# A change to a kernel

A Trainium2 kernel in raw Bass. Each change is traced through the code before it is run; then its result is given, and at the end why.

## The inputs

From the reference program:

~~~python
D_MODEL = 1024
BATCH = 1
SEQ = 1024
DEPTH = 2
GRID_W = 64
CTX_LEN = 256
Q_BLOCK = 128
ROPE_BASE = 10000.0
RMS_EPS = 1e-6
LN_EPS = 1e-5
MLA_HEADS = 8
MLA_Q_LORA = 384
MLA_KV_LORA = 256
MLA_NOPE = 64
MLA_ROPE = 32
MLA_V = 64
MLA_QK = MLA_NOPE + MLA_ROPE
MLA_SCALE = MLA_QK ** -0.5
HEAD_DIM = 64
GQA_HEADS = 8
GQA_KV_HEADS = 2
GQA_GROUP = GQA_HEADS // GQA_KV_HEADS
GQA_SCALE = HEAD_DIM ** -0.5
MIX_WIDTH = MLA_HEADS * MLA_V + GQA_HEADS * HEAD_DIM
IN_SPLITS = (MLA_Q_LORA,
             MLA_Q_LORA + MLA_KV_LORA,
             MLA_Q_LORA + MLA_KV_LORA + MLA_ROPE,
             MLA_Q_LORA + MLA_KV_LORA + MLA_ROPE + GQA_HEADS * HEAD_DIM,
             MLA_Q_LORA + MLA_KV_LORA + MLA_ROPE + (GQA_HEADS + GQA_KV_HEADS) * HEAD_DIM)
IN_COLS = MLA_Q_LORA + MLA_KV_LORA + MLA_ROPE + (GQA_HEADS + 2 * GQA_KV_HEADS) * HEAD_DIM
N_GROUPS = 4
EXPERTS_PER_GROUP = 8
N_EXPERTS = N_GROUPS * EXPERTS_PER_GROUP
TOP_K = 2
D_FF_EXPERT = 512
MOE_BLOCK = 128
def setup_inputs(seed: int = 0) -> dict:
    key = jax.random.key(seed)
    ks = jax.random.split(key, 26)
    f32 = jnp.float32
    L, D = DEPTH, D_MODEL
    def nrm(k, shape, scale):
        return jax.random.normal(k, shape, f32) * scale
    return {
        "x": nrm(ks[0], (BATCH, SEQ, D), 1.0),
        "c": nrm(ks[1], (BATCH, D), 1.0),
        "ctx": nrm(ks[2], (BATCH, CTX_LEN, D), 1.0),
        "c_ctx": nrm(ks[3], (D,), 1.0),
        "w_ada": nrm(ks[4], (L, D, 6 * D), D ** -0.5),
        "b_ada": nrm(ks[5], (L, 6 * D), 0.02),
        "w_in": nrm(ks[6], (L, D, IN_COLS), D ** -0.5),
        "g_q_a": 1.0 + nrm(ks[7], (L, MLA_Q_LORA), 0.02),
        "w_q_b": nrm(ks[8], (L, MLA_Q_LORA, MLA_HEADS * MLA_QK), MLA_Q_LORA ** -0.5),
        "g_kv_a": 1.0 + nrm(ks[9], (L, MLA_KV_LORA), 0.02),
        "w_kv_b": nrm(ks[10], (L, MLA_KV_LORA, MLA_HEADS * (MLA_NOPE + MLA_V)), MLA_KV_LORA ** -0.5),
        "g_gqa_q": 1.0 + nrm(ks[11], (L, HEAD_DIM), 0.02),
        "g_gqa_k": 1.0 + nrm(ks[12], (L, HEAD_DIM), 0.02),
        "w_o": nrm(ks[13], (L, MIX_WIDTH, D), MIX_WIDTH ** -0.5 * BETA),
        "ln1_g": 1.0 + nrm(ks[14], (L, D), 0.02),
        "ln1_b": nrm(ks[15], (L, D), 0.02),
        "w_router_grp": nrm(ks[16], (L, D, N_GROUPS), D ** -0.5),
        "b_router_grp": nrm(ks[17], (L, N_GROUPS), 0.01),
        "w_router_exp": nrm(ks[18], (L, D, N_EXPERTS), D ** -0.5),
        "b_router_exp": nrm(ks[19], (L, N_EXPERTS), 0.01),
        "w_gate": nrm(ks[20], (L, N_EXPERTS, D, D_FF_EXPERT), D ** -0.5),
        "w_up": nrm(ks[21], (L, N_EXPERTS, D, D_FF_EXPERT), D ** -0.5),
        "w_down": nrm(ks[22], (L, N_EXPERTS, D_FF_EXPERT, D), D_FF_EXPERT ** -0.5 * BETA),
        "ln2_g": 1.0 + nrm(ks[23], (L, D), 0.02),
        "ln2_b": nrm(ks[24], (L, D), 0.02),
    }
def setup_inputs(seed=0):
    import zlib
    import numpy as np
    out = dict(_drawn_inputs(seed))
    spreads = {}
    factors = {'ctx': 4.284,
     'g_q_a': 8.0,
     'g_kv_a': 8.0,
     'g_gqa_q': 8.0,
     'g_gqa_k': 8.0,
     'b_router_grp': 8.0,
     'b_router_exp': 6.266}
    for name, (base, spread) in spreads.items():
        noise = np.random.default_rng([zlib.crc32(name.encode()), seed]).standard_normal(out[name].shape)
        drawn = base * np.exp(spread * noise) if base else spread * noise
        out[name] = __import__('jax').numpy.asarray(drawn.astype(out[name].dtype))
    for name, factor in factors.items():
        out[name] = (out[name] * factor).astype(out[name].dtype)
    return out
~~~

## The kernel

This version passes the check below. Parts that the changes do not touch are left out, as marked.

~~~python
import numpy as np
import concourse.bass as bass
from concourse import mybir
from contextlib import ExitStack, contextmanager
F32 = mybir.dt.float32
I32 = mybir.dt.int32
F32R = mybir.dt.float32r
ALU = mybir.AluOpType
ACT = mybir.ActivationFunctionType
AX = mybir.AxisListType
P = 128
D = 1024
SEQ = 1024
CTX = 256
DEPTH = 2
KC = D // P
CT = CTX // P
LT = SEQ // P
NT = CT + LT
# ... lines 20 to 23 left out
H_MLA, QLORA, KVLORA, NOPE, ROPE, VD = 8, 384, 256, 64, 32, 64
QK = NOPE + ROPE
MLA_SCALE = QK ** -0.5
H_GQA, H_KV, HD = 8, 2, 64
# ... lines 28 to 33 left out
Z_ALL = Z_V + H_KV * HD
# ... lines 35 to 42 left out
NJ = NB + NB % 2 + 2
FAR = 1 << 20
class Chain:
    def __init__(self, eng, sem):
        self.eng, self.sem, self.base, self.n = eng, sem, 0, 0
    def start(self, base):
        self.base, self.n = base, 0
    def step(self, ins):
        ins.then_inc(self.sem, 1)
        self.n += 1
        return self.base + self.n
    def link(self, ins):
        self.eng.wait_ge(self.sem, self.step(ins) + 1)
# ... lines 56 to 66 left out
def projections(nc, A, S, C, R, layer):
    last_layer = layer == DEPTH - 1
    first_layer = layer == 0
    ZW = Z_ALL // 3
    with ExitStack() as cx:
# ... lines 72 to 74 left out
        def sem(name, start=1):
            return new_semaphore(f"{name}{layer}", start)
        w_in = sb("w_in", [P, KC, Z_ALL])
        w_q = sb("w_q", [P, QLORA // P, H_MLA * QK])
        w_kv = sb("w_kv", [P, KVLORA // P, H_MLA * (NOPE + VD)])
        g_col = sb("g_col", [P, 5])
        g_row = sb("g_row", [P, G_ALL, HD])
        mod = sb("mod", [P, 2, 2, KC])
        modt = sb("modt", [P, NT, 2, KC])
        xt = sb("xt", [P, D])
        hT = sb("hT", [P, KC, P])
# ... lines 86 to 101 left out
        qT = [sb(f"qT{n}", [QK, H_MLA, P], F32R) for n in range(2)]
        kT = [sb(f"kT{n}", [QK, H_MLA, P], F32R) for n in range(2)]
        gqT = sb("gqT", [P, H_GQA, P], F32R)
        gkT = sb("gkT", [P, 2 * H_KV, P], F32R)
# ... lines 106 to 111 left out
        if first_layer:
            ad_w = sb("ad_w", [P, AD_BUF, AD_K, AD_N])
            ad_row = sb("ad_row", [P, AD_STEPS, AD_Q])
            ad_c = sb("ad_c", [P, 2, KC])
            ad_silu = sb("ad_silu", [P, KC, 32])
# ... lines 117 to 120 left out
            mod_turned, mod_taken, ad_stored = sem("mod_turned"), sem("mod_taken"), sem("ad_stored")
        else:
            cy = sb("cy", [P, TOPK, D])
            cbc = sb("cbc", [P, 4, D])
            cx_in = sb("cx_in", [P, D])
            cv = sb("cv", [P, D])
            cu = sb("cu", [P, D])
            cn = sb("cn", [P, D])
            cstats = sb("cstats", [P, 2, 6])
            cmv = sb("cmv", [P, 2])
            cveps = sb("cveps", [P, 1])
            crstd = sb("crstd", [P, 1])
# ... lines 133 to 152 stand in the diff
        def ad_piece(step, q):
            at = step * AD_N
            w = A["w_ada"][at // (6 * D)].rearrange("(p a) n -> p a n", a=KC)
# ... lines 156 to 188 stand in the diff
            def gather(t):
                pool.dma_start(cy[:, :, :], S["y_s"].rearrange("(t p k) n -> t p k n", p=P, k=TOPK)[t]).then_inc(y_loaded, 16)
            def spread(t):
                pool.wait_ge(mv_ready, t + 2)
                nc.gpsimd.tensor_tensor(cveps[:, :], cmv[:, 1:2], C["eps"][:, 15:16], ALU.add).then_inc(c_veps, 1)
                pool.wait_ge(c_veps, t + 2)
                nc.gpsimd.tensor_tensor(crstd[:, :], cveps[:, :], C["mhalf"][:, 0:1], ALU.pow).then_inc(c_scaled, 1)
                pool.wait_ge(c_scaled, t + 2)
                nc.gpsimd.tensor_scalar(cshift[:, :], cmv[:, 0:1], crstd[:, 0:1], -1.0, ALU.mult, ALU.mult).then_inc(c_rstd, 1)
            def finish(t):
                pool.wait_ge(c_normed, t + 2)
                nc.gpsimd.tensor_tensor(cn[:, :], cn[:, :], cbc[:, 2, :], ALU.mult).then_inc(c_gained, 1)
# ... lines 201 to 204 left out
                nc.gpsimd.tensor_tensor(xt[:, :], cn[:, :], cbc[:, 3, :], ALU.add).then_inc(x_ready, 1)
            if not first_layer:
                gather(0)
            if first_layer:
# ... lines 209 to 213 left out
                bias = A["b_ada"].rearrange("l n -> (l n)").rearrange("(i j n) -> j i n", j=4, n=AD_Q)
                for j in range(4):
                    pool.dma_start(ad_row[32 * j:32 * j + 2, :, :], bias[j].partition_broadcast(2)).then_inc(ad_bias, 16)
# ... lines 217 to 219 left out
            with nc.allow_non_contiguous_dma(reason="a few thousand column entries"):
                if not first_layer:
                    for s in range(2):
                        for n, part in enumerate((0, 1)):
                            o = layer * 6 * D + part * D
                            pool.dma_start(mod[:, s, n, :], S["ada"][s, o:o + D].rearrange("(a p) -> p a", p=P)).then_inc(prep, 16)
                pool.dma_start(g_col[:, 0:3], A["g_q_a"][layer].rearrange("(a p) -> p a", p=P)).then_inc(prep, 16)
                pool.dma_start(g_col[:, 3:5], A["g_kv_a"][layer].rearrange("(a p) -> p a", p=P)).then_inc(prep, 16)
            pool.dma_start(r_a[:, 0, :], A["g_gqa_q"][layer].partition_broadcast(P)).then_inc(prep, 16)
            pool.dma_start(r_a[:, 1, :], A["g_gqa_k"][layer].partition_broadcast(P)).then_inc(prep, 16)
            def norm(t):
                pool.wait_ge(norm_in, t + 2)
                pool.wait_ge(act_step, 2 * t + 3)
                nc.gpsimd.tensor_tensor(ms[:, :], ms[:, :], C["eps"][:, 0:2 + G_ALL], ALU.add).then_inc(eps_added, 1)
# ... lines 234 to 240 stand in the diff
                    spread(t)
                    finish(t)
                pool.wait_ge(y_used, 4)
                gather(3)
                spread(2)
                for t in range(1, NT):
                    norm(t - 1)
                    if t + 1 < NT:
                        finish(t + 1)
                    if t + 2 < NT:
                        pool.wait_ge(y_used, t + 4)
# ... lines 252 to 255 left out
            else:
                def ad_load(step):
                    for q in range(AD_BUF):
                        pool.wait_ge(ad_used, AD_BUF * (step - 1) + q + 2)
                        pool.dma_start(ad_w[:, q], ad_piece(step, q)).then_inc(ad_full[q], 16)
# ... lines 261 to 266 left out
        def _(act):
            def part_a1(t, g):
                act.wait_ge(t_full, g + 2)
                act.wait_ge(z_full, 3 * t + 1)
                for k in range(4):
                    ins = nc.scalar.activation(hT[:, k, :], tp[0][:, k, :], ACT.Identity,
                                               bias=modt[:, bass.ds(t, 1), 0, k:k + 1].rearrange("p a b -> p (a b)"),
                                               scale=modt[:, bass.ds(t, 1), 1, k:k + 1].rearrange("p a b -> p (a b)"))
                ins.then_inc(freed[0], 1)
            def load_x(t):
                if first_layer:
                    src = A["ctx"][0] if isinstance(t, int) and t < CT else A["x"][0]
                    at = t if isinstance(t, int) and t < CT else t - CT
                else:
                    src, at = S["x_s"], t
                act.dma_start(xt[:, :], src.rearrange("(t p) n -> t p n", p=P)[bass.ds(at, 1)]
                              .rearrange("a p n -> p (a n)")).then_inc(x_loaded, 16)
            def load_old(t):
                act.wait_ge(c_used, t + 1)
                act.dma_start(cx_in[:, :], S["x_s"].rearrange("(t p) n -> t p n", p=P)[bass.ds(t, 1)]
                              .rearrange("a p n -> p (a n)")).then_inc(old_x, 16)
            def first_y(t):
                act.wait_ge(y_loaded, 16 * (t + 1))
                act.wait_ge(y_used, t + 1)
                nc.scalar.activation(cv[:, :], cy[:, 0, :], ACT.Copy,
                                     scale=R["wt"][:, 0, bass.ds(t, 1)]).then_inc(y_first, 1)
# ... lines 293 to 296 left out
            def store_x(t):
                act.wait_ge(x_ready, t + 2)
                act.dma_start(S["x_s"].rearrange("(t p) n -> t p n", p=P)[bass.ds(t, 1)]
                              .rearrange("a p n -> p (a n)"), xt[:, :]).then_inc(x_stored, 16)
            def part_a2(t):
                act.wait_ge(z_full, 3 * t + 2)
                nc.scalar.activation(z[:, 0:ZW], zp[:, 0, 0:ZW], ACT.Copy).then_inc(z_act, 1)
# ... lines 304 to 311 left out
                nc.scalar.activation(qa[:, 0:3, :].rearrange("p a n -> p (a n)"), z[:, 0:QLORA], ACT.Copy,
                                     scale=rstd[:, 0:1])
                nc.scalar.activation(qa[:, 3:5, :].rearrange("p a n -> p (a n)"), z[:, QLORA:Z_KR], ACT.Copy,
                                     scale=rstd[:, 1:2]).then_inc(qa_ready, 1)
            def part_b1(t, g):
                act.wait_ge(t_full, g + 4)
                act.wait_ge(up_full, 4 * t + 1)
                nc.scalar.activation(qaT[:, 0:3, :], tp[0][:, 0:3, :], ACT.Copy).then_inc(freed[0], 1)
                for n in range(2):
                    act.wait_ge(up_full, 4 * t + n + 2)
                    nc.scalar.activation(q_tok[:, 4 * n:4 * n + 4, :], up[:, n, 0:4 * QK].rearrange("p (h d) -> p h d", h=4),
                                         ACT.Copy, scale=MLA_SCALE).then_inc(up_act, 1)
                act.wait_ge(up_full, 4 * t + 4)
                kv = up[:, 0, :].rearrange("p (h d) -> p h d", h=4)
                nc.scalar.activation(k_tok[:, 0:4, 0:NOPE], kv[:, :, 0:NOPE], ACT.Copy)
                act.wait_ge(q_stored, 16 * NST * t + 1)
                nc.scalar.activation(v[:, 0:4 * VD].rearrange("p (h d) -> p h d", h=4),
                                     kv[:, :, NOPE:NOPE + VD], ACT.Copy).then_inc(up_act, 1)
                act.wait_ge(dve_step, PRE + A2 + 6 + t * (A2 + B1) + 1)
                nc.scalar.activation(gq2[:, :, 0, :], g_tok[:, 0:H_GQA, :], ACT.Copy)
                nc.scalar.activation(gk2[:, 0, :, :, :], g_tok[:, H_GQA:G_ALL, :].unsqueeze(2).to_broadcast([P, H_KV, 2, HD]),
                                     ACT.Copy).then_inc(g_hi, 1)
            def part_b2(t, g):
                act.wait_ge(q_stored, 16 * NST * t + 1)
                for n, dst in enumerate((kT, kT, qT, qT)):
                    act.wait_ge(t_full, g + 5 + n + 1)
                    h0 = 4 * (n % 2)
                    nc.scalar.activation(dst[0][:, h0:h0 + 4, :], tp[n % 2][0:QK, :, :], ACT.Copy).then_inc(hi_done, 1)
                act.wait_ge(t_full, g + 10)
                nc.scalar.activation(gqT[:, 0:4, :], tp[0][:, :, :], ACT.Copy).then_inc(freed[0], 1)
                act.wait_ge(t_full, g + 12)
                nc.scalar.activation(gkT[:, 0:2, :], tp[0][:, 0:2, :], ACT.Copy).then_inc(freed[0], 1)
            if first_layer:
                with nc.allow_non_contiguous_dma(reason="two vectors in columns"):
                    act.dma_start(ad_c[:, 0, :], A["c_ctx"].rearrange("(p a) -> p a", a=KC)).then_inc(ad_small, 16)
                    act.dma_start(ad_c[:, 1, :], A["c"][0].rearrange("(p a) -> p a", a=KC)).then_inc(ad_small, 16)
            if first_layer:
                load_x(0)
# ... lines 350 to 374 stand in the diff
                load_x(1)
            else:
                for t in (1, 2):
                    first_y(t)
                    load_old(t + 1)
                    normed(t)
            def tile(t, ahead=True, load=True):
                g = 2 + TG * (t - 1)
                part_a1(t, g)
                if first_layer:
                    if load:
# ... lines 386 to 393 left out
                if not first_layer and load:
                    load_old(t + 3)
                part_b2(t - 1, g)
                if not first_layer and ahead:
                    normed(t + 2)
            if first_layer:
# ... lines 400 to 411 left out
            if not first_layer:
                act.wait_ge(x_stored, 16 * NT + 1)
        @block.vector
        def _(dve):
            ch = Chain(dve, dve_step)
            def turn(dst, src, heads, half, table, tile):
                w = 4 * half
                cos = table[:, bass.ds(tile, 1), 0, :].to_broadcast([P, heads, w])
                sin = table[:, bass.ds(tile, 1), 1, :].to_broadcast([P, heads, w])
                a, b = r_a[:, 0:heads, 0:w], r_b[:, 0:heads, 0:w]
                ch.step(nc.vector.tensor_tensor(a, src, cos, ALU.mult))
                for part in range(2):
                    for h in range(2):
                        o, i = part * 2 * half + h * half, part * 2 * half + (1 - h) * half
                        last = ch.step(nc.vector.tensor_tensor(b[:, :, o:o + half], src[:, :, i:i + half],
                                                               sin[:, :, o:o + half], ALU.mult))
                dve.wait_ge(dve_step, last + 1)
                ch.link(nc.vector.tensor_tensor(dst, a, b, ALU.add))
            def part_a1(t, g):
                dve.wait_ge(t_full, g + 3)
                dve.wait_ge(z_full, 3 * t + 1)
                for k in range(4, KC):
                    ins = nc.vector.tensor_scalar(hT[:, k, :], tp[1][:, k - 4, :],
                                                  modt[:, bass.ds(t, 1), 1, k:k + 1].rearrange("p a b -> p (a b)"),
                                                  modt[:, bass.ds(t, 1), 0, k:k + 1].rearrange("p a b -> p (a b)"),
                                                  ALU.mult, ALU.add)
                ins.then_inc(freed[1], 1)
            def part_b1(t, g, later=None):
                dve.wait_ge(t_full, g + 5)
                dve.wait_ge(up_full, 4 * t + 1)
                nc.vector.tensor_copy(qaT[:, 3:5, :], tp[1][:, 0:2, :]).then_inc(freed[1], 1)
# ... lines 443 to 445 left out
                dve.wait_ge(up_act, 3 * t + 3)
# ... lines 447 to 451 left out
                dve.wait_ge(q_stored, 16 * NST * t + 1)
                nc.vector.tensor_copy(v[:, 4 * VD:8 * VD].rearrange("p (h d) -> p h d", h=4),
                                      kv[:, :, NOPE:NOPE + VD]).then_inc(up_dve, 1)
                ch.step(nc.vector.tensor_copy(v[:, 8 * VD:10 * VD], vg[:, :]))
                dve.wait_ge(g_hi, t + 2)
# ... lines 457 to 461 left out
                if later is not None:
                    spread_of(later)
            def part_a2(t, later=None):
                for n in (1, 2):
                    dve.wait_ge(z_full, 3 * t + n + 2)
                    nc.vector.tensor_copy(z[:, n * ZW:(n + 1) * ZW], zp[:, n, 0:ZW]).then_inc(z_out, 1)
# ... lines 468 to 470 left out
                nc.vector.tensor_reduce(ms[:, 2:2 + G_ALL], sq[:, :, :], AX.X, ALU.add).then_inc(norm_in, 1)
                ch.step(nc.vector.tensor_copy(vg[:, :], z[:, Z_V:Z_ALL]))
                ch.step(nc.vector.tensor_copy(q_tok[:, H_MLA, NOPE:QK], z[:, Z_KR:Z_G]))
                if later is not None:
                    weigh(later)
                dve.wait_ge(norm_out, t + 2)
                ch.link(nc.vector.tensor_tensor(gn[:, :, :], zg,
                                                rstd[:, 2:2 + G_ALL].unsqueeze(2).to_broadcast([P, G_ALL, HD]), ALU.mult))
                ch.link(nc.vector.tensor_tensor(gn[:, :, :], gn[:, :, :], g_row[:, :, :], ALU.mult))
            def part_b2(t, g):
                dve.wait_ge(q_stored, 16 * NST * t + 1)
                for n, dst in enumerate((kT, kT, qT, qT)):
                    h0 = 4 * (n % 2)
                    dve.wait_ge(hi_done, 4 * t + n + 2)
                    nc.vector.tensor_tensor(dst[1][:, h0:h0 + 4, :], tp[n % 2][0:QK, :, :],
                                            dst[0][:, h0:h0 + 4, :].bitcast(F32), ALU.subtract).then_inc(freed[n % 2], 1)
                dve.wait_ge(t_full, g + 11)
                nc.vector.tensor_copy(gqT[:, 4:8, :], tp[1][:, :, :]).then_inc(freed[1], 1)
                dve.wait_ge(t_full, g + 13)
                nc.vector.tensor_copy(gkT[:, 2:4, :], tp[1][:, 0:2, :]).then_inc(freed[1], 1)
            def weigh(t):
                dve.wait_ge(y_first, t + 2)
                dve.wait_ge(c_normed, t + 1)
                nc.vector.scalar_tensor_tensor(cu[:, :], cy[:, 1, :], R["wt"][:, 1, bass.ds(t, 1)], cv[:, :], ALU.mult, ALU.add).then_inc(y_used, 1)
            def gated(t):
                dve.wait_ge(y_used, t + 2)
                gate = 0 if isinstance(t, int) and t < CT else 1
                nc.vector.tensor_tensor(cu[:, :], cu[:, :], cbc[:, gate, :], ALU.mult).then_inc(c_step, 1)
            def spread_of(t):
                dve.wait_ge(c_step, 3 * t + 2)
                dve.wait_ge(old_x, 16 * (t + 1))
                nc.vector.scalar_tensor_tensor(cu[:, :], cx_in[:, :], ALPHA, cu[:, :], ALU.mult, ALU.add).then_inc(c_used, 1)
                dve.wait_ge(c_used, t + 2)
                for n in range(2):
                    nc.vector.bn_stats(cstats[:, n, :], cu[:, n * 512:(n + 1) * 512]).then_inc(c_step, 1)
                dve.wait_ge(c_step, 3 * t + 4)
                nc.vector.memset(cfill[:, :], 0.0)
                nc.vector.bn_aggr(cmv[:, :], cstats[:, :, :]).then_inc(mv_ready, 1)
            def ad_take(step):
                if not first_layer:
                    return
                dve.wait_ge(ad_used, AD_BUF * (step + 1) + 1)
                row = ad_row[:, bass.ds(step, 1), :].rearrange("p a n -> p (a n)")
                nc.vector.tensor_tensor(row, adp[:, 0:AD_Q], row, ALU.add).then_inc(ad_out, 1)
            if first_layer:
                dve.wait_ge(ad_bias, 64)
                ad_take(0)
                ad_take(1)
                dve.wait_ge(mod_turned, 2)
                for s in range(2):
                    for n in range(2):
# ... lines 522 to 552 stand in the diff
                part_a1(t, g)
                part_a2(t - 1, t + 2 if ahead else None)
                assert ch.n == A2
                ad_take(t + 2)
                part_b1(t - 1, g, t + 2 if ahead else None)
                assert ch.n == A2 + B1
                part_b2(t - 1, g)
            if first_layer:
                with dve.Fori(1, NT) as t:
                    tile(t, False)
            else:
                with dve.Fori(1, NT - 2) as t:
# ... lines 565 to 567 left out
            ch.start(PRE + (NT - 1) * (A2 + B1))
# ... lines 569 to 572 left out
        def _(pe):
            ident = C["ident"]
            def bank_free(b, n):
                pe.wait_ge(freed[b], n + 1)
            def part_x(t, taken):
                if first_layer:
                    pe.wait_ge(x_loaded, 16 * (t + 1) + 1)
                else:
                    pe.wait_ge(x_ready, t + 2)
                for b in range(2):
                    bank_free(b, taken)
                    for k in range(4):
                        ins = nc.tensor.transpose(tp[b][:, k, :], xt[:, bass.ts(4 * b + k, P)], ident[:, :])
# ... lines 586 to 595 left out
            def part_z(t, n, taken=None, chunks=range(KC)):
# ... lines 597 to 604 left out
                for k in chunks:
                    ins = nc.tensor.matmul(zp[:, n, 0:ZW], hT[:, k, :], w_in[:, k, n * ZW:(n + 1) * ZW],
                                           start=(k == 0), stop=(k == KC - 1))
                if KC - 1 in chunks:
# ... lines 609 to 612 left out
            def part_up(t, taken):
                bank_free(0, taken + 1)
                HW = 4 * QK
                for n in range(2):
                    if n == 0:
                        pe.wait_ge(up_act, 3 * t + 1)
                        pe.wait_ge(up_dve, t + 1)
                    for k in range(3):
                        ins = nc.tensor.matmul(up[:, n, 0:HW], qaT[:, k, :], w_q[:, k, n * HW:(n + 1) * HW],
# ... lines 622 to 624 left out
                for n in range(2):
                    pe.wait_ge(up_act, 3 * t + n + 2)
                    for k in range(2):
                        ins = nc.tensor.matmul(up[:, n, :], qaT[:, 3 + k, :], w_kv[:, k, n * 512:(n + 1) * 512],
                                               start=(k == 0), stop=(k == 1))
                    ins.then_inc(up_full, 1)
            def part_heads(t, taken, between=None):
                pe.wait_ge(dve_step, PRE + A2 + B1 + t * (A2 + B1) + 1)
                pe.wait_ge(up_act, 3 * t + 4)
                pe.wait_ge(up_dve, t + 2)
                gg = gq2[:, :, :, :].bitcast(F32).rearrange("p h a d -> p (h a d)")
                kk = gk2[:, :, :, :, :].bitcast(F32).rearrange("p a h b d -> p (a h b d)")
                groups([[(k_tok[:, h, :], QK) for h in range(4)], [(k_tok[:, h, :], QK) for h in range(4, 8)],
                           [(q_tok[:, h, :], QK) for h in range(4)], [(q_tok[:, h, :], QK) for h in range(4, 8)],
                           [(gg[:, bass.ts(j, P)], P) for j in range(4)], [(gg[:, bass.ts(j, P)], P) for j in range(4, 8)],
                           [(kk[:, bass.ts(j, P)], P) for j in range(2)], [(kk[:, bass.ts(j, P)], P) for j in range(2, 4)]], taken, between)
            def part_ad(step):
                if not first_layer:
                    return
                pe.wait_ge(ad_out, step + 1)
                for q in range(AD_BUF):
                    pe.wait_ge(ad_full[q], 16 * (step + 1))
                    for k in range(q * AD_K, (q + 1) * AD_K):
                        for j in range(4):
                            ins = nc.tensor.matmul(adp[32 * j:32 * j + 32, 0:AD_Q], ad_silu[:, k, :],
                                                   ad_w[:, q, k % AD_K, j * AD_Q:(j + 1) * AD_Q],
                                                   start=(k == 0), stop=(k == KC - 1))
                    ins.then_inc(ad_used, 1)
            if first_layer:
                pe.wait_ge(silu_done, 2)
                part_ad(0)
                part_ad(1)
                pe.wait_ge(ad_out, 3)
                for n in range(2):
# ... lines 659 to 670 stand in the diff
                part_ad(t + 2)
                part_z(t, 0, taken)
                part_b1(t - 1, taken + 1)
                part_up(t - 1, taken + 1)
                part_z(t, 1)
                part_heads(t - 1, taken + 2, lambda k: part_z(t, 2, chunks=[k]))
            taken = 1 + 6 * (NT - 1)
            part_b1(NT - 1, taken)
            part_up(NT - 1, taken)
            part_heads(NT - 1, taken + 1)
def attention(nc, S, C, layer):
    G0 = H_MLA // 2
    first_layer = layer < DEPTH - 1
    U = []
    for pair in range(HEADS // 2):
        if first_layer:
            U.append((pair, 0, CT, CT))
        for half in range(2):
            U.append((pair, CT + half * LT // 2, LT // 2, NT))
# ... lines 690 to 695 left out
    def ahead(u, k):
# ... lines 697 to 699 left out
        if k < 6 and n + 1 < len(LATENT):
            return [(LATENT[n + 1], k + 2)] + ([(u + 1, k - 2)] if k >= 2 and U[u + 1][3] == CT else [])
# ... lines 702 to 704 left out
    def turned(u, k):
# ... lines 706 to 708 left out
        if k == 6 and n + 1 < len(LATENT):
            return ([u + 1] if U[u + 1][3] == CT else []) + [LATENT[n + 1]]
        return []
    early = [0, 1] if first_layer else [0]
# ... lines 713 to 731 left out
    with ExitStack() as cx:
# ... lines 733 to 735 left out
        def sem(n):
            return new_semaphore(f"at_{n}{layer}", 0)
# ... lines 738 to 767 left out
        def _(sp):
# ... lines 769 to 782 left out
            def load_k(pair):
                for x in range(2):
                    sp.dma_start(km[0:QK, pair % 2, x].bitcast(F32), S["k_mla"][x, :, 2 * pair:2 * pair + 2, :]).then_inc(k_loaded[pair % 2], 16)
# ... lines 786 to 792 left out
            def store(u):
                pair, t0, na, kb, nq = place(u)
                sp.wait_ge(ot_ready, u + 1)
                sp.dma_start(S["o_s"][t0:t0 + na, :, pair, :].rearrange("a p n -> p a n"), ot[:, u % 2, 0:na, :]).then_inc(o_stored[u % 2], 16)
# ... lines 797 to 803 left out
            sp.dma_start(kg[:, :, :].bitcast(F32), S["k_gqa"][:, 0:H_KV, :]).then_inc(g_loaded, 16)
            sp.dma_start(kl[0:HD, :, :].bitcast(F32), S["k_gqa"][0:HD, H_KV:2 * H_KV, :]).then_inc(g_loaded, 16)
# ... lines 806 to 926 left out
        def _(act):
# ... lines 928 to 936 left out
            def take_values(u):
# ... lines 938 to 941 left out
                nc.scalar.activation(raw[:, u % 2, 0:nq], op[:, 0:nq], ACT.Copy).then_inc(op_taken, 1)
            def take_sums(u):
                nq = U[u][2] * P
                act.wait_ge(r_full, u + 1)
                nc.scalar.activation(den[:, u % 2, 0:nq], op[:, 0:nq], ACT.Copy).then_inc(den_taken, 1)
            def take_row(v):
# ... lines 948 to 952 left out
                nc.scalar.activation(nmT[0:2 * na, n % 2, :], sc[0:2 * na, 1280:1408], ACT.Copy).then_inc(nm_out, 1)
            ones = C["ones"][:, 0:1]
            for s in range(2):
                nc.scalar.activation(km[QK:QK + 1, s, 0].rearrange("p h n -> p (h n)"),
                                     ones[QK:QK + 1, :].to_broadcast([1, 2 * NT * P]), ACT.Copy).then_inc(ones_set, 1)
            nc.scalar.activation(kl[HD:HD + 1, :, :].rearrange("p h n -> p (h n)"),
                                 ones[HD:HD + 1, :].to_broadcast([1, H_KV * NT * P]), ACT.Copy).then_inc(ones_set, 1)
# ... lines 960 to 973 left out
        def _(dve):
# ... lines 975 to 978 left out
            def accumulate(u, k):
# ... lines 980 to 990 left out
                nc.vector.tensor_tensor(out, before, pt[:, j % PT, :, 0:nq], ALU.add).then_inc(acc_done, 1)
# ... lines 992 to 1032 left out
def pool_rstd(nc, pool, C, mv, veps, rstd, mv_ready, eps_done, rstd_ready, t):
    pool.wait_ge(mv_ready, t + 2)
    nc.gpsimd.tensor_tensor(veps[:, :], mv[:, 1:2], C["eps"][:, 15:16], ALU.add).then_inc(eps_done, 1)
    pool.wait_ge(eps_done, t + 2)
    nc.gpsimd.tensor_tensor(rstd[:, :], veps[:, :], C["mhalf"][:, 0:1], ALU.pow).then_inc(rstd_ready, 1)
def mix_and_route(nc, A, S, C, LG, layer):
# ... lines 1039 to 1044 left out
    with ExitStack() as cx:
# ... lines 1046 to 1048 left out
        def sem(n, start=1):
            return new_semaphore(f"mr_{n}_{name}", start)
# ... lines 1051 to 1071 left out
        w_loaded, v_loaded, o_loaded, x_loaded = sem("w_loaded"), sem("v_loaded", 0), sem("o_loaded"), sem("x_loaded")
# ... lines 1073 to 1083 left out
        def _(sp):
            def load(t):
                sp.dma_start(ot[:, :, :], S["o_s"][bass.ds(t + first, 1)].rearrange("a p c n -> p (a c) n")).then_inc(o_loaded, 16)
            load(0)
            sp.dma_start(w_o[:, :, :], A["w_o"][layer].rearrange("(a p) n -> p a n", p=P)).then_inc(w_loaded, 16)
# ... lines 1089 to 1092 left out
        def _(pool):
            for stream in streams:
                for n, part in enumerate((2, 3, 4)):
                    c0 = layer * 6 * D + part * D
                    pool.dma_start(bc[:, stream, n, :], S["ada"][stream, c0:c0 + D].partition_broadcast(P)).then_inc(v_loaded, 16)
            pool.dma_start(ln[:, 0, :], A["ln1_g"][layer].partition_broadcast(P)).then_inc(v_loaded, 16)
            pool.dma_start(ln[:, 1, :], A["ln1_b"][layer].partition_broadcast(P)).then_inc(v_loaded, 16)
            pool.dma_start(w_r[:, :, 0:NGRP], A["w_router_grp"][layer].rearrange("(p a) n -> p a n", a=KC)).then_inc(v_loaded, 16)
            pool.dma_start(w_r[:, :, NGRP:NR], A["w_router_exp"][layer].rearrange("(p a) n -> p a n", a=KC)).then_inc(v_loaded, 16)
            pool.dma_start(b_r[:, 0:NGRP], A["b_router_grp"][layer].partition_broadcast(P)).then_inc(v_loaded, 16)
            pool.dma_start(b_r[:, NGRP:NR], A["b_router_exp"][layer].partition_broadcast(P)).then_inc(v_loaded, 16)
# ... lines 1104 to 1106 left out
        def _(act):
            def take_o(t):
                act.wait_ge(o_loaded, 16 * (t + 1) + 1)
                act.wait_ge(mix_full, 2 * t + 1)
                nc.scalar.activation(oT[:, :, :], ot[:, :, :], ACT.Copy).then_inc(o_taken, 1)
            def take_h(t):
                act.wait_ge(t_full, 2 * t + 2)
                nc.scalar.activation(hT[:, 0:4, :], tp[0][:, :, :], ACT.Copy).then_inc(t_act, 1)
            def load_x(t):
# ... lines 1116 to 1120 left out
                act.dma_start(xt[:, :], src).then_inc(x_loaded, 16)
            def store(t):
                act.wait_ge(x1_ready, t + 2)
                act.dma_start(row(S["x_s"], t), x1[:, :]).then_inc(out_stored, 16)
                act.wait_ge(h_ready, t + 2)
                act.dma_start(row(S["h_s"], t), h[:, :]).then_inc(out_stored, 16)
# ... lines 1127 to 1142 left out
        def _(pe):
# ... lines 1144 to 1166 left out
            pe.wait_ge(w_loaded, 17)
# ... lines 1168 to 1175 left out
        def _(dve):
# ... lines 1177 to 1180 left out
            def norm(t, stream):
# ... lines 1182 to 1187 left out
                dve.wait_ge(x_loaded, 16 * (t + 1) + 1)
# ... lines 1189 to 1199 left out
                nc.vector.tensor_tensor(h[:, :].rearrange("p (a q) -> p q a", a=KC), hs[:, :].rearrange("p (q a) -> p q a", a=KC),
                                        bc[:, stream, 1, :].rearrange("p (q a) -> p q a", a=KC), ALU.add).then_inc(h_ready, 1)
# ... lines 1202 to 1221 left out
def routing(nc, S, C, R, layer):
# ... lines 1223 to 1226 left out
    with ExitStack() as cx:
# ... lines 1228 to 1230 left out
        def sem(n, start=1):
            return new_semaphore(f"rt_{n}{layer}", start)
# ... lines 1233 to 1248 left out
        before = sb("before", [P, nt + 1, NE])
# ... lines 1250 to 1267 left out
        step, shifted, exps = sem("step"), sem("shifted"), sem("exps")
# ... lines 1269 to 1294 left out
        def _(dve):
# ... lines 1296 to 1327 left out
            V.tensor_tensor(before[:, nt, :], before[:, nt - 1, :], cnt[:, nt - 1, :], ALU.add).then_inc(cnt_ready, 1)
# ... lines 1329 to 1367 left out
            V.tensor_tensor(in_step[:, :, :, :], in_step[:, :, :, :],
                            T["row"][:, :, t0:NT].unsqueeze(3).to_broadcast([P, TOPK, nt, nj]), ALU.mult).then_inc(slots_ready, 1)
# ... lines 1370 to 1386 left out
def experts(nc, A, S, C, R, layer):
# ... lines 1388 to 1393 left out
    with ExitStack() as cx:
# ... lines 1395 to 1397 left out
        def sem(n, start=1):
            return new_semaphore(f"ex_{n}{layer}", start)
# ... lines 1400 to 1417 left out
        x_loaded = [sem(f"x_loaded{u}", 0) for u in range(2)]
# ... lines 1419 to 1428 left out
        def _(pool):
            def rows_in(u, b):
                pool.indirect_dma_start(xb[:, u, :], None, S["h_s"][:, :], bass.IndirectOffsetOnAxis(R["src"][:, b:b + 1], 0),
                                        bounds_check=NT * P - 1, oob_is_err=False).then_inc(x_loaded[u], 16)
# ... lines 1433 to 1457 left out
        def _(sp):
            n = filled(sp)
            for b in range(nb):
                u = b % 2
                with sp.If(b < n):
                    for p in range(PIECES):
                        sp.wait_ge(raw_full[u][p], 16 * (b // 2 + 2))
                    sp.wait_ge(x_loaded[u], 16 * (b // 2 + 2))
# ... lines 1466 to 1468 left out
        def _(pe):
            def turn_x(u, loads, k):
                if k == 0:
                    pe.wait_ge(x_loaded[u], 16 * loads)
# ... lines 1473 to 1531 left out
        def _(act):
            def take_x(b, k):
                act.wait_ge(x_turned, 2 * b + k + 2)
                nc.scalar.activation(xh[:, 4 * k:4 * k + 4, :], tx[k][:, :, :], ACT.Copy).then_inc(xh_done, 1)
            def high(u, p, loads, used):
# ... lines 1537 to 1540 left out
                nc.scalar.activation(wh[:, q], wr[:, u, p], ACT.Copy).then_inc(hi_done, 1)
            def take_h(b, k):
                act.wait_ge(h_turned, 2 * b + k + 2)
                nc.scalar.activation(hh[:, 2 * k:2 * k + 2, :], th[k][:, 0:2, :], ACT.Copy).then_inc(hh_done, 1)
            def out(b, u, m):
                act.wait_ge(y_full, 2 * b + m + 2)
                nc.scalar.activation(y[:, u, m * 512:(m + 1) * 512], yp[:, m * 512:(m + 1) * 512], ACT.Copy).then_inc(y_out, 1)
# ... lines 1548 to 1613 left out
def combine(nc, A, S, C, R, layer, out):
# ... lines 1615 to 1617 left out
    with ExitStack() as cx:
# ... lines 1619 to 1621 left out
        def sem(n, start=1):
            return new_semaphore(f"cb_{n}{layer}", start)
# ... lines 1624 to 1633 left out
        gathered, w_loaded, x_loaded = [sem(f"gathered{t}", 0) for t in range(nt)], sem("w_loaded"), sem("x_loaded")
# ... lines 1635 to 1643 left out
        def _(sp):
# ... lines 1645 to 1647 left out
            sp.dma_start(bc[:, 0, :], S["ada"][0, c0:c0 + D].partition_broadcast(P)).then_inc(w_loaded, 16)
            sp.dma_start(bc[:, 1, :], S["ada"][1, c0:c0 + D].partition_broadcast(P)).then_inc(w_loaded, 16)
            sp.dma_start(bc[:, 2, :], A["ln2_g"][layer].partition_broadcast(P)).then_inc(w_loaded, 16)
            sp.dma_start(bc[:, 3, :], A["ln2_b"][layer].partition_broadcast(P)).then_inc(w_loaded, 16)
# ... lines 1652 to 1655 left out
            with sp.Fori(0, nt) as t:
                sp.wait_ge(x_used, t + 1)
                sp.dma_start(xt[:, :], xs[bass.ds(t + t0, 1)].rearrange("a p n -> p (a n)")).then_inc(x_loaded, 16)
                sp.wait_ge(x2_ready, t + 2)
                sp.dma_start(dst[bass.ds(t, 1)].rearrange("a p n -> p (a n)"), x2[:, :]).then_inc(out_stored, 16)
            sp.wait_ge(out_stored, 16 * nt + 1)
        @block.vector
        def _(dve):
            ch = Chain(dve, steps)
            dve.wait_ge(w_loaded, 65)
            for gate, first, n in ((0, 0, CT), (1, CT, LT)):
# ... lines 1667 to 1669 left out
                for i in range(n):
# ... lines 1671 to 1679 left out
                    dve.wait_ge(x_loaded, 16 * (t + 1) + 1)
                    nc.vector.scalar_tensor_tensor(u[:, :], xt[:, :], ALPHA, u[:, :], ALU.mult, ALU.add).then_inc(x_used, 1)
# ... lines 1682 to 1691 left out
def backbone(nc, A, consts, out, stop=None):
    S = {}
    def dram(name, shape):
        S[name] = nc.dram_tensor(name, shape, F32, kind="Internal").ap()
# ... lines 1696 to 1723 left out
        for layer in range(DEPTH):
# ... lines 1725 to 1742 left out
def constants():
# ... lines 1744 to 1753 left out
    step = np.arange(NJ)
# ... lines 1755 to 1778 left out
def kernel(**inputs):
# ... lines 1780 to 1782 left out
    arrays, A, consts = {}, {}, {}
    for name in _INS:
        a = np.ascontiguousarray(inputs[name])
        arrays[f"in_{name}"] = a
        A[name] = nc.dram_tensor(f"in_{name}", a.shape, mybir.dt.from_np(a.dtype), kind="ExternalInput").ap()
    for name, a in constants().items():
        arrays[f"const_{name}"] = a
        consts[name] = nc.dram_tensor(f"const_{name}", a.shape, F32, kind="ExternalInput").ap()
# ... lines 1791 to 1794 left out
~~~

## The check

Each version is built for the chip and then run in the instruction-level simulator with its race detector on. The run must end, and the outputs must be finite and agree with the reference within bounds. A version can fail by a data race, a semaphore race, a deadlock, NaN or inf, wrong values, a read of memory that it has not written, or a refusal by the build. The simulator fills memory that was never written with NaN and refuses most reads of bytes that still belong to an earlier tile.

## Change 1, to the kernel above

~~~diff
--- before.py
+++ after.py
@@ -133,20 +133,21 @@
             cshift = sb("cshift", [P, 1])
             cfill = sb("cfill", [P, 1])
             y_loaded, rows_loaded, old_x = sem("y_loaded", 0), sem("rows_loaded", 0), sem("old_x", 0)
+            gate_loaded = sem("gate_loaded", 0)
             y_first, y_used, c_step, mv_ready = sem("y_first"), sem("y_used"), sem("c_step"), sem("mv_ready")
             c_rstd, c_normed, c_gained, x_ready, x_stored = sem("c_rstd"), sem("c_normed"), sem("c_gained"), sem("x_ready"), sem("x_stored")
             c_veps, c_scaled, c_used = sem("c_veps"), sem("c_scaled"), sem("c_used")
-        w_loaded, x_loaded = sem("w_loaded"), sem("x_loaded")
+        w_loaded, x_loaded, z_loaded = sem("w_loaded"), sem("x_loaded"), [sem(f"z_loaded{n}", 0) for n in range(3)]
         prep = sem("prep", 0)
         t_full, freed, hi_done = sem("t_full"), [sem("freed0"), sem("freed1")], sem("hi_done")
         z_full, z_out = sem("z_full"), sem("z_out")
         z_act, norm_in, norm_out, qa_ready = sem("z_act"), sem("norm_in"), sem("norm_out"), sem("qa_ready")
         up_full, up_act, up_dve = sem("up_full"), sem("up_act"), sem("up_dve")
         modt_ready, q_stored, eps_added = sem("modt_ready"), sem("q_stored"), sem("eps_added")
-        g_hi, t_loaded = sem("g_hi"), sem("t_loaded")
+        g_hi, t_loaded, modt_done = sem("g_hi"), sem("t_loaded"), sem("modt_done")
         dve_step, act_step, pool_step = sem("dve_step"), sem("act_step"), sem("pool_step")
         block = cx.enter_context(nc.Block())
-        PRE, A2, B1 = 8, 5, 16
+        PRE, A2, B1 = 7, 5, 16
         TG = 12
         NST = 7
         NPREP = 64 if first_layer else 128
@@ -156,33 +157,62 @@
             return w[:, q * AD_K:(q + 1) * AD_K, at % (6 * D):at % (6 * D) + AD_N]
         @block.sync
         def _(sp):
-            def store(t, ends=0):
-                for b in range(2):
-                    sp.wait_ge(freed[b], 1 + 6 * t + 6 - ends + 1)
-                for n in range(2):
-                    sp.dma_start(S["q_mla"][bass.ds(t, 1), n].rearrange("a p h n -> p (a h) n"),
-                                 qT[n][:, :, :].bitcast(F32)).then_inc(q_stored, 16)
-                    sp.dma_start(S["k_mla"][n, :, :, bass.ds(t * P, P)], kT[n][:, :, :].bitcast(F32)).then_inc(q_stored, 16)
-                sp.dma_start(S["q_gqa"][bass.ds(t, 1)].rearrange("a p h n -> p (a h) n"), gqT[:, :, :].bitcast(F32)).then_inc(q_stored, 16)
-                sp.dma_start(S["k_gqa"][:, :, bass.ds(t * P, P)], gkT[:, :, :].bitcast(F32)).then_inc(q_stored, 16)
+            def put_v(t):
                 sp.dma_start(S["v_s"].rearrange("(t p) n -> t p n", p=P)[bass.ds(t, 1)]
                              .rearrange("a p n -> p (a n)"), v[:, :]).then_inc(q_stored, 16)
+            def put_k(t, n):
+                sp.dma_start(S["k_mla"][n, :, :, bass.ds(t * P, P)], kT[n][:, :, :].bitcast(F32)).then_inc(q_stored, 16)
+            def put_q(t, n):
+                sp.dma_start(S["q_mla"][bass.ds(t, 1), n].rearrange("a p h n -> p (a h) n"),
+                             qT[n][:, :, :].bitcast(F32)).then_inc(q_stored, 16)
+            def put_gq(t):
+                sp.dma_start(S["q_gqa"][bass.ds(t, 1)].rearrange("a p h n -> p (a h) n"), gqT[:, :, :].bitcast(F32)).then_inc(q_stored, 16)
+            def put_gk(t):
+                sp.dma_start(S["k_gqa"][:, :, bass.ds(t * P, P)], gkT[:, :, :].bitcast(F32)).then_inc(q_stored, 16)
+            def store(t):
+                for b in range(2):
+                    sp.wait_ge(freed[b], 1 + 6 * t + 6 + 1)
+                for n in range(2):
+                    put_q(t, n)
+                    put_k(t, n)
+                put_gq(t)
+                put_gk(t)
+                put_v(t)
+            def store_last(t):
+                def both(n):
+                    for b in range(2):
+                        sp.wait_ge(freed[b], 6 * t + 2 + n)
+                sp.wait_ge(up_act, 3 * t + 4)
+                sp.wait_ge(up_dve, t + 2)
+                sp.wait_ge(dve_step, PRE + (A2 + B1) * (t + 1) + 1)
+                put_v(t)
+                both(2)
+                for n in range(2):
+                    put_k(t, n)
+                both(3)
+                for n in range(2):
+                    put_q(t, n)
+                both(4)
+                put_gq(t)
+                both(5)
+                put_gk(t)
             w = A["w_in"][layer].rearrange("(a p) n -> p a n", p=P)
+            for n in range(3):
+                sp.dma_start(w_in[:, :, n * ZW:(n + 1) * ZW], w[:, :, n * ZW:(n + 1) * ZW]).then_inc(z_loaded[n], 16)
+            sp.dma_start(w_q[:, :, :], A["w_q_b"][layer].rearrange("(a p) n -> p a n", p=P)).then_inc(w_loaded, 16)
+            sp.dma_start(w_kv[:, :, :], A["w_kv_b"][layer].rearrange("(a p) n -> p a n", p=P)).then_inc(w_loaded, 16)
             sp.dma_start(rope_mla[:, :, :, :], C["dram"]["rope_mla"]).then_inc(t_loaded, 16)
             sp.dma_start(rope_gqa[:, :, :, :], C["dram"]["rope_gqa"]).then_inc(t_loaded, 16)
-            sp.dma_start(w_in[:, :, :], w).then_inc(w_loaded, 16)
-            sp.dma_start(w_q[:, :, :], A["w_q_b"][layer].rearrange("(a p) n -> p a n", p=P)).then_inc(w_loaded, 16)
-            sp.dma_start(w_kv[:, :, :], A["w_kv_b"][layer].rearrange("(a p) n -> p a n", p=P)).then_inc(w_loaded, 16)
             store(0)
             with sp.Fori(2, NT) as t:
                 store(t - 1)
-            store(NT - 1, 1)
             if first_layer:
                 sp.wait_ge(ad_out, AD_STEPS + 1)
                 ada = S["ada"].rearrange("s (i j n) -> s i j n", j=4, n=AD_Q)
                 for j in range(4):
                     sp.dma_start(ada[:, :, j, :], ad_row[32 * j:32 * j + 2, :, :]).then_inc(ad_stored, 16)
                 sp.wait_ge(ad_stored, 65)
+            store_last(NT - 1)
             sp.wait_ge(q_stored, 16 * NST * NT + 1)
         @block.gpsimd
         def _(pool):
@@ -234,7 +264,7 @@
                 pool.wait_ge(eps_added, t + 2)
                 nc.gpsimd.tensor_tensor(rstd[:, :], ms[:, :], C["mhalf"][:, 0:2 + G_ALL], ALU.pow).then_inc(norm_out, 1)
             if not first_layer:
-                pool.wait_ge(rows_loaded, 64)
+                pool.wait_ge(rows_loaded, 32)
                 for t in range(2):
                     pool.wait_ge(y_used, t + 2)
                     gather(t + 1)
@@ -350,25 +380,24 @@
             else:
                 load_old(0)
                 o = (layer - 1) * 6 * D + 5 * D
-                act.dma_start(cbc[:, 0, :], S["ada"][0, o:o + D].partition_broadcast(P)).then_inc(rows_loaded, 16)
-                act.dma_start(cbc[:, 1, :], S["ada"][1, o:o + D].partition_broadcast(P)).then_inc(rows_loaded, 16)
+                act.dma_start(cbc[:, 0, :], S["ada"][0, o:o + D].partition_broadcast(P)).then_inc(gate_loaded, 16)
                 act.dma_start(cbc[:, 2, :], A["ln2_g"][layer - 1].partition_broadcast(P)).then_inc(rows_loaded, 16)
                 act.dma_start(cbc[:, 3, :], A["ln2_b"][layer - 1].partition_broadcast(P)).then_inc(rows_loaded, 16)
+                act.dma_start(cbc[:, 1, :], S["ada"][1, o:o + D].partition_broadcast(P)).then_inc(gate_loaded, 16)
             if first_layer:
                 act.wait_ge(ad_small, 33)
                 act.wait_ge(ad_clear, 2)
                 nc.scalar.activation(ad_silu[:, :, 0:2].rearrange("p a s -> p s a"), ad_c[:, :, :], ACT.Silu).then_inc(silu_done, 1)
                 act.wait_ge(mod_taken, 2)
             else:
-                act.wait_ge(prep, NPREP)
-            nc.scalar.activation(modt[:, 0:CT], mod[:, 0:1].to_broadcast([P, CT, 2, KC]), ACT.Copy)
-            nc.scalar.activation(modt[:, CT:NT], mod[:, 1:2].to_broadcast([P, LT, 2, KC]), ACT.Copy).then_inc(modt_ready, 1)
-            if not first_layer:
                 first_y(0)
                 load_old(1)
                 normed(0)
                 store_x(0)
-            act.wait_ge(dve_step, PRE + 1)
+                act.wait_ge(prep, NPREP)
+            nc.scalar.activation(modt[:, 0:CT], mod[:, 0:1].to_broadcast([P, CT, 2, KC]), ACT.Copy)
+            nc.scalar.activation(modt[:, CT:NT], mod[:, 1:2].to_broadcast([P, LT, 2, KC]), ACT.Copy).then_inc(modt_ready, 1)
+            act.wait_ge(modt_done, 2)
             part_a1(0, 0)
             if first_layer:
                 act.wait_ge(t_full, 3)
@@ -522,31 +551,35 @@
                         ins = nc.vector.tensor_copy(mod[:, s, n, :].rearrange("p (j m) -> p j m", m=2),
                                                     tp[0][:, 2 * n:2 * n + 2, :].rearrange("p m (j s) -> p j m s", j=4)[:, :, :, s])
                 ins.then_inc(mod_taken, 1)
+            if not first_layer:
+                dve.wait_ge(gate_loaded, 32)
+                weigh(0)
+                gated(0)
+                spread_of(0)
             dve.wait_ge(prep, NPREP)
             dve.wait_ge(modt_ready, 2)
-            ch.step(nc.vector.tensor_scalar(modt[:, :, 1, :], modt[:, :, 1, :], 1.0, None, ALU.add))
+            nc.vector.tensor_scalar(modt[:, :, 1, :], modt[:, :, 1, :], 1.0, None, ALU.add).then_inc(modt_done, 1)
             ch.step(nc.vector.tensor_scalar(g_row[:, 0:H_GQA, :], r_a[:, 0:1, :].to_broadcast([P, H_GQA, HD]),
                                             GQA_SCALE, None, ALU.mult))
             ch.step(nc.vector.tensor_copy(g_row[:, H_GQA:G_ALL, :], r_a[:, 1:2, :].to_broadcast([P, H_KV, HD])))
+            dve.wait_ge(modt_done, 2)
+            part_a1(0, 0)
+            ad_take(2)
             if not first_layer:
-                dve.wait_ge(rows_loaded, 64)
-                weigh(0)
-                gated(0)
-                spread_of(0)
-            dve.wait_ge(w_loaded, 49)
+                weigh(1)
+                gated(1)
+                spread_of(1)
+            dve.wait_ge(w_loaded, 33)
             dve.wait_ge(t_loaded, 33)
             for k in range(3):
                 ch.step(nc.vector.tensor_scalar(w_q[:, k, :], w_q[:, k, :], g_col[:, k:k + 1], None, ALU.mult))
             for k in range(2):
                 ch.step(nc.vector.tensor_scalar(w_kv[:, k, :], w_kv[:, k, :], g_col[:, 3 + k:4 + k], None, ALU.mult))
             assert ch.n == PRE
-            part_a1(0, 0)
-            ad_take(2)
             if not first_layer:
-                for t in (1, 2):
-                    weigh(t)
-                    gated(t)
-                    spread_of(t)
+                weigh(2)
+                gated(2)
+                spread_of(2)
             def tile(t, ahead):
                 g = 2 + TG * (t - 1)
                 ch.start((t - 1) * (A2 + B1) + PRE)
@@ -659,12 +692,13 @@
                     for m in range(2):
                         ins = nc.tensor.transpose(tp[0][:, 2 * n + m, :], ad_row[:, n, m * P:(m + 1) * P], ident[:, :])
                 ins.then_inc(mod_turned, 1)
-            pe.wait_ge(dve_step, PRE + 1)
-            pe.wait_ge(w_loaded, 49)
+                pe.wait_ge(mod_taken, 2)
             part_x(0, 0)
             part_ad(2)
             for n in range(3):
+                pe.wait_ge(z_loaded[n], 16)
                 part_z(0, n, 0 if n == 0 else None)
+            pe.wait_ge(dve_step, PRE + 1)
             with pe.Fori(1, NT) as t:
                 taken = 1 + 6 * (t - 1)
                 part_x(t, taken)
~~~

### Trace

1. Hunks in order.
 - a. Semaphores: `gate_loaded` (start 0), three `z_loaded[n]` (start 0) and `modt_done` (start 1). `PRE` goes from 8 to 7.
 - b. SP: `store` is split into `put_*`, and `store_last` replaces `store(NT - 1, 1)`. `w_in` is loaded in three column pieces, the rope loads come after the weights, and the `ada` store comes before the last tile's store.
 - c. Pool: `rows_loaded` 64 becomes 32.
 - d. ACT: gate rows count on `gate_loaded`. In layer 1 the modt copies come after `store_x(0)`. The wait before `part_a1(0, 0)` is `modt_done` 2.
 - e. DVE: combine of tile 0 comes first, the modt add counts on `modt_done`, and `part_a1(0, 0)` and tile 1's combine precede the weight scaling.
 - f. PE: `mod_taken` wait in layer 0, a `z_loaded[n]` wait before each `part_z(0, n)`, and the `dve_step` wait after them.

2. Chain count. The remaining `ch.step` calls before the assert are 2 for `g_row`, 3 for `w_q` and 2 for `w_kv`, giving 7 = `PRE`. `dve_step` starts at 1, so `wait_ge(dve_step, PRE + 1)` asks for 8, the value after all seven. Tiles restart at `(t - 1) * 21 + PRE`, which is 7 for t=1. The count agrees.

3. Is `w_in` complete when PE reads it? The width is 384+256+32+512+128+128 = 1440, and `ZW` = 480, so three pieces cover it. `part_z(0, n)` reads exactly columns `n * ZW:(n + 1) * ZW` after `pe.wait_ge(z_loaded[n], 16)`. Each semaphore starts at 0 and has one DMA. The Trainium skill on DMA says only the full 16 means that all data landed, and one semaphore per transfer meets that. Later tiles come after these waits on PE. The inner run is 480 contiguous floats, with partitions in dim 0 on the SBUF side, so the operand is legal.

4. `w_q`, `w_kv`: two DMAs on `w_loaded` from 1 give 33, and DVE waits for 33. PE reads scaled weights first in `part_up(0)` inside the loop, after `dve_step` 8. The scaling itself follows the DVE wait, so PE needs no separate `w_loaded` wait. `rope_*` still has `t_loaded` 33 before the first `turn`.

5. Does PE's `part_x(0, 0)` overwrite `tp[0]` while the modulation columns are still read there? In layer 0 the transposes of `ad_row` write `tp[0]`, and DVE copies them out with `mod_taken`. `bank_free(b, 0)` asks `freed` for 1 and stops nothing. The new `pe.wait_ge(mod_taken, 2)`, inside the `if first_layer:` body, orders it. In layer 1 nothing used `tp` earlier in the block, and `x_ready` 2 guards `xt`.

6. `modt`: ACT writes both ranges, `modt_ready` reaches 2, and DVE adds 1.0 and raises `modt_done` to 2. ACT and DVE both wait for 2 before `part_a1(0, 0)`. The DVE wait is needed too, since the Trainium skill on VectorE says the pipeline drain does not make a same-engine read-after-write safe; it is present.

7. `g_row` lost no ordering: its first read in `part_a2(0)` follows a `ch.link` whose wait covers count 8 and more. `r_a` is overwritten by `turn` only after that link.

8. Layer 1 start, run for a cycle.
 - ACT: `first_y(0)` needs `y_loaded` 16 from `gather(0)`. `load_old(1)` needs `c_used` 2.
 - DVE: `gate_loaded` 32, then `weigh(0)` with `y_first` 2, `gated(0)`, and `spread_of(0)` with `c_step` 2, `old_x` 16, and `c_step` 4 after two `bn_stats`. `c_used` becomes 2. None of these needs modt.
 - Pool: `rows_loaded` 32, `y_used` 2, `gather(1)`, `spread(0)`, `finish(0)`.
 - ACT: `normed(0)`, `store_x(0)` on `x_ready` 2, then `prep` 128, issued by Pool before its `rows_loaded` wait. Then the modt copies.
 - DVE passes `modt_ready`. PE has passed `x_ready` 2, both `part_a1` run, and `part_z(0, n)` follows.
 The middle of `finish` and `normed` is left out; in the old version tile 0 also had to be finished before PE's first transposition, so no PE step can be needed there.

9. Tiles 1 and 2. ACT `first_y(1)` after `part_a1(0, 0)`. DVE `weigh(1)` needs `y_first` 3 and `c_normed` 2, and gives `y_used` 3. Pool then issues `gather(2)` and does `spread(1)` on `mv_ready` 3. ACT `load_old(2)` wants `c_used` 3 from `spread_of(1)`, ahead of the weight waits. `load_old(3)` wants 4 from `spread_of(2)` after the scaling, which waits only on SP's loads. `weigh(2)` wants `c_normed` 3 from `normed(1)`, which precedes it in ACT's dependencies. No cycle. `cmv` is rewritten at tile 1 only after `c_normed` 2, which follows Pool's reads of tile 0.

10. Rows: gates 0 and 1 are two DMAs on `gate_loaded` = 32, waited for by DVE before `gated(0)`. Rows 2 and 3 are two DMAs on `rows_loaded` = 32, waited for by Pool before `finish`. Each reader has its own rows.

11. Layer 0 `ad_take(2)` now precedes the scaling. It wants `ad_used` from `part_ad(2)`, which PE reaches after `part_x(0)` and `ad_out` 3, neither tied to `dve_step` now. Pool's placement of the load is left out. In the old order it already had to precede PE's loop, before the first `norm`. PE's later `dve_step` wait is met after this. It closes.

12. `store_last(9)`. Before tile 9's b parts, `freed[b]` = 1 + 10 + 45 = 56. qaT makes 57, heads n=0 and 1 make 58 on banks 0 and 1, n=2 and 3 make 59, gq 60, gk 61. `both(2)` waits for 6·9+4 = 58: both kT halves, high and low, since the DVE subtraction follows `hi_done`. `both(3)` = 59: qT. `both(4)` = 60 and `both(5)` = 61: gqT and gkT. Could ACT's and DVE's increments of `freed[0]` swap? Each next fill of `tp[0]` waits for the former release, so they are ordered.

13. `put_v(9)`: ACT's quarter-heads raise `up_act` to 1+30 = 31, and the wait is 3·9+4 = 31. DVE's part raises `up_dve` to 11, and the wait is 11. The vg part is a chain step, covered by `7 + 21·10 + 1` = 218, the final count.

14. `q_stored` now rises before `part_b2(9)` waits for 16·7·9+1 = 1009. Can `put_v`'s 16 stand in for an unfinished older store? `put_v(9)` is issued only after `up_act` 31 and `up_dve` 11, and both engines waited for 1009 in `part_b1(9)` before those increments. The 63 older DMAs had therefore all landed, and no different increment can meet the wait. The final wait of 1121 = 16·7·10+1 matches seven puts in the last tile.

15. `ada` store before the last store: SP waits for the last `ad_out`, raised by `ad_take(11)` in DVE's tile 9. That depends on stores up to tile 8 at most, already issued by the SP loop (t-1 = 1..8). The later `part_b1(9)` wait of 1009 needs the same issued stores. No cycle. `ad_stored` reaches 65.

16. Weighing: no fault was found. The riskiest new access is `put_v(9)` sharing `q_stored` with waits still ahead, closed by `act.wait_ge(q_stored, 16 * NST * t + 1)` and its DVE twin in `part_b1`. Next is PE's early write of `tp[0]`, closed by `pe.wait_ge(mod_taken, 2)`. Forecast: the version should pass.

Verdict before the run: it passes the check (chance of passing: 88 in 100).

### Result

The version passed the check.

## Why change 1 passed

A near version failed with a semaphore race:

~~~text
SemaphoreRace: Activation (I-360) waits for semaphore $139 dve_step0 >= 2, which can be met by SP (I-99) (incremented it to 1), DVE (I-619) (incremented it to 2) and also by DVE (I-619) (incremented it to 2), DVE (I-620) (incremented it to 3), DVE (I-621) (incremented it to 4): on hardware the wait may pass after either.
~~~

From that version to this one:

~~~diff
--- before.py
+++ after.py
@@ -145,8 +145,8 @@
         up_full, up_act, up_dve = sem("up_full"), sem("up_act"), sem("up_dve")
         modt_ready, q_stored, eps_added = sem("modt_ready"), sem("q_stored"), sem("eps_added")
-        g_hi, t_loaded = sem("g_hi"), sem("t_loaded")
+        g_hi, t_loaded, modt_done = sem("g_hi"), sem("t_loaded"), sem("modt_done")
         dve_step, act_step, pool_step = sem("dve_step"), sem("act_step"), sem("pool_step")
         block = cx.enter_context(nc.Block())
-        PRE, A2, B1 = 8, 5, 16
+        PRE, A2, B1 = 7, 5, 16
         TG = 12
         NST = 7
@@ -398,5 +398,5 @@
             nc.scalar.activation(modt[:, 0:CT], mod[:, 0:1].to_broadcast([P, CT, 2, KC]), ACT.Copy)
             nc.scalar.activation(modt[:, CT:NT], mod[:, 1:2].to_broadcast([P, LT, 2, KC]), ACT.Copy).then_inc(modt_ready, 1)
-            act.wait_ge(dve_step, 2)
+            act.wait_ge(modt_done, 2)
             part_a1(0, 0)
             if first_layer:
@@ -559,9 +559,9 @@
             dve.wait_ge(prep, NPREP)
             dve.wait_ge(modt_ready, 2)
-            ch.step(nc.vector.tensor_scalar(modt[:, :, 1, :], modt[:, :, 1, :], 1.0, None, ALU.add))
+            nc.vector.tensor_scalar(modt[:, :, 1, :], modt[:, :, 1, :], 1.0, None, ALU.add).then_inc(modt_done, 1)
             ch.step(nc.vector.tensor_scalar(g_row[:, 0:H_GQA, :], r_a[:, 0:1, :].to_broadcast([P, H_GQA, HD]),
                                             GQA_SCALE, None, ALU.mult))
             ch.step(nc.vector.tensor_copy(g_row[:, H_GQA:G_ALL, :], r_a[:, 1:2, :].to_broadcast([P, H_KV, HD])))
-            dve.wait_ge(dve_step, 2)
+            dve.wait_ge(modt_done, 2)
             part_a1(0, 0)
             ad_take(2)
~~~

The easiest place to break was the early release of `part_a1(0, 0)`. ACT needs the 1.0 added to `modt` but should not wait for the weight scaling. The near version used `act.wait_ge(dve_step, 2)`. DVE continued stepping `dve_step` without waiting for ACT or for its own earlier step, and SP's start increment was ordered with neither, so the message lists two ways to meet the wait: SP I-99 and DVE I-619, or, without SP's increment, DVE I-619, I-620 and I-621. These are likely the `modt` add and the two `g_row` steps. The deciding rule comes from the message: a wait must not be one that can also be met by a further increment ordered neither after the wait nor after the increments that the wait counts.

Here the add alone raises `modt_done` from 1 to 2, and both engines wait for 2. `PRE` falls to 7 because one step left the chain. The kernel before the change had ACT wait for `PRE + 1` = 9, the end of its eight-step batch. The remaining PE wait for 8 is also a batch end: DVE's next step follows `part_a1(1, g)`, whose `t_full` wait needs PE's `part_x(1)`, issued after that PE wait.

Both listed ways include I-619, so the near fault would likely leave `modt` correct on a chip (not run).

The trace in hindsight. Steps 2 and 6 decided it: seven chain steps, and a separate semaphore for the `modt` add. Step 6 closed only the memory order ("ACT and DVE both wait for 2") and did not say why the wait could not be the near version's `act.wait_ge(dve_step, 2)`, which is what the near run shows. The riskiest place named, `put_v(9)`, is sound: 1 + 16·63 = 1009 is awaited by both engines before its release. Steps 8, 11 and 12 lean partly on left-out lines: the middle of `finish` and `normed`, Pool's third load, and the bank waits inside `groups`. The pass settles these doubts for the simulator only.

To carry over. When a wait is moved from the end of a step chain to an intermediate count, check whether the producer can go on incrementing without being ordered after the waiter or after the counted increments; if it can, give that one result its own semaphore and recount the chain's constants.
